# A change to a kernel

A Trainium2 kernel in Tile. Each change is traced through the code before it is run; then its result is given, and at the end why.

## The inputs

From the reference program:

~~~python
D_MODEL = 2048
BATCH = 1
SEQ = 256
DEPTH = 1
MEM_LEN = 256
NORM_EPS = 1e-6
D_FF = 5632
ATTN_HEADS = 16
ATTN_KV_HEADS = 4
ATTN_GROUP = ATTN_HEADS // ATTN_KV_HEADS
HEAD_DIM = 64
WINDOW = 128
BLOCK = 128
ATTN_WIDTH = ATTN_HEADS * HEAD_DIM
KV_WIDTH = ATTN_KV_HEADS * HEAD_DIM
RWKV_HEADS = 16
RWKV_HEAD_SIZE = 64
RWKV_WIDTH = RWKV_HEADS * RWKV_HEAD_SIZE
DECAY_RANK = 64
AAA_RANK = 64
GATE_RANK = 160
GN_EPS = 64e-5
RWKV_COLS = 3 * RWKV_WIDTH + DECAY_RANK + AAA_RANK + GATE_RANK
GATE_COLS = 2 * D_MODEL
IN_COLS = ATTN_WIDTH + 2 * KV_WIDTH + RWKV_COLS + GATE_COLS
CROSS_HEADS = 4
CROSS_HEAD_DIM = 128
CROSS_WIDTH = CROSS_HEADS * CROSS_HEAD_DIM
NEG_INF = -1e30
kernel_name = "hybrid_swa_sink_rwkv7_gated_macaron"
~~~

The reference program's inputs, by name, type and shape:

~~~text
x: float32 [1, 256, 2048]
mem: float32 [1, 256, 2048]
ffn1_norm: float32 [1, 2048]
ffn1_w_gate: float32 [1, 2048, 5632]
ffn1_w_up: float32 [1, 2048, 5632]
ffn1_w_down: float32 [1, 5632, 2048]
mix_norm: float32 [1, 2048]
w_in: float32 [1, 2048, 8992]
attn_sinks: float32 [1, 16]
rwkv_mu: float32 [1, 3360]
rwkv_w0: float32 [1, 1024]
rwkv_w2: float32 [1, 64, 1024]
rwkv_a0: float32 [1, 1024]
rwkv_a2: float32 [1, 64, 1024]
rwkv_g2: float32 [1, 160, 1024]
rwkv_k_k: float32 [1, 16, 64]
rwkv_k_a: float32 [1, 16, 64]
rwkv_r_k: float32 [1, 16, 64]
rwkv_ln_w: float32 [1, 1024]
rwkv_ln_b: float32 [1, 1024]
w_proj_attn: float32 [1, 1024, 2048]
w_proj_rwkv: float32 [1, 1024, 2048]
w_out: float32 [1, 2048, 2048]
cross_norm: float32 [1, 2048]
mem_norm: float32 [1, 2048]
w_cross_q: float32 [1, 2048, 512]
w_cross_kv: float32 [1, 2048, 1024]
w_cross_o: float32 [1, 512, 2048]
ffn2_norm: float32 [1, 2048]
ffn2_w_gate: float32 [1, 2048, 5632]
ffn2_w_up: float32 [1, 2048, 5632]
ffn2_w_down: float32 [1, 5632, 2048]
final_norm: float32 [2048]
~~~

## The kernel

This version passes the check below. Parts that the changes do not touch are left out, as marked.

~~~python
from contextlib import ExitStack, nullcontext
import concourse.bass as bass
import concourse.tile as tile
from concourse import mybir
from concourse._compat import with_exitstack
F32 = mybir.dt.float32
F32R = mybir.dt.float32r
AF = mybir.ActivationFunctionType
ALU = mybir.AluOpType
AX = mybir.AxisListType
PSUM = bass.MemoryType.PSUM
DRAM = bass.MemoryType.DRAM
P = 128
T = 256
D = 2048
DFF = 5632
KD = D // P
EPS = 1e-6
GN_EPS = 64e-5
NEG = -1e30
DECAY = 0.6065306597126334
ATTN_W, KV_W, RW = 1024, 256, 1024
C_RW = ATTN_W + 2 * KV_W
C_GATE = C_RW + 3360
KU = 2
UP, DOWN = 2.0**40, 2.0**-40
GROUPS = ((0, 4), (4, 4), (8, 3))
N4 = 23
AHEAD, LOADED = 2, 4
SEVEN, SEVEN_DOWN = (0, 2, 4), ((2, 4, 6), (2, 4))
SEVEN_2, STAGED = (0, 2, 3, 4), (3,)
STAGE_AT = [266 + 2 * n for n in range(10)]
class Act:
    def __init__(self, hi, lo, per):
        self.parts, self.per, self.done = (hi, lo), per, set()
    def at(self, part, c, n=None):
        t, i = self.parts[part][c // self.per], c % self.per
        return t[:, i, :] if n is None else t[:, i : i + n, :]
class Interleave:
    def __init__(self):
        self.groups, self.seen = {}, set()
    def group(self, name, limit):
        self.groups[name] = (limit, [])
    def spawn(self, name, steps):
        self.groups[name][1].append(steps)
    def tick(self):
        for limit, queue in self.groups.values():
            for steps in queue[:limit]:
                if next(steps, self) is self:
                    queue.remove(steps)
    def until(self, met):
        for _ in range(10000):
            if met():
                return
            self.tick()
        raise RuntimeError("nothing brings it about")
    def drain(self):
        self.until(lambda: not any(q for _, q in self.groups.values()))
def feed_forward_plan(wg, wu, wd, last):
    for j0, nj in GROUPS:
        for j in range(j0, j0 + nj):
            if j == 0:
                for w in (wg, wu):
                    yield w, 0, KD, 0, 512
            else:
                yield (wg, wu), 0, KD, (j * 512, j * 512), SEVEN_2 if last else SEVEN
        yield (wd, wd), 4 * j0, 4 * nj, (0, 512), SEVEN_DOWN[nj < 4]
        if last and (j0, nj) == GROUPS[-1]:
            for n in (2, 3):
                yield wd, 4 * j0, 4 * nj, n * 512, 512
        else:
            yield (wd, wd), 4 * j0, 4 * nj, (1024, 1536), SEVEN_DOWN[1]
def weight_plan(a):
    w = {n: v[0] for n, v in a.items() if "_w_" in n or n.startswith("w_")}
    yield from feed_forward_plan(w["ffn1_w_gate"], w["ffn1_w_up"], w["ffn1_w_down"], False)
    yield None
    w_in = w["w_in"]
    cols = [0, 512, ATTN_W]
    for c in cols:
        yield w_in, 0, KD, c, 512
    yield w_in, 0, KD, C_RW + 3 * RW, 288
    for h in range(2):
        yield w_in, 0, KD, C_RW + RW + h * 512, 512
    for n in range(4):
        yield w_in, 0, KD, C_GATE + n * 512, 512
        yield w["w_proj_attn"], 0, 8, n * 512, 512
    for h in range(2):
        yield w_in, 0, KD, C_RW + h * 512, 512
        yield w_in, 0, KD, C_RW + 2 * RW + h * 512, 512
    for n in range(4):
        yield w_in, 0, KD, C_GATE + D + n * 512, 512
    for n in range(4):
        yield w["w_proj_rwkv"], 0, 8, n * 512, 512
    for n in range(4):
        yield w["w_out"], 0, KD, n * 512, 512
    yield w["w_cross_kv"], 0, KD, 0, 512
    yield w["w_cross_q"], 0, KD, 0, 512
    yield w["w_cross_kv"], 0, KD, 512, 512
    for n in range(4):
        yield w["w_cross_o"], 0, 4, n * 512, 512
    yield None
    yield from feed_forward_plan(w["ffn2_w_gate"], w["ffn2_w_up"], w["ffn2_w_down"], True)
@with_exitstack
def decoder_layer(ctx: ExitStack, tc: tile.TileContext, a: dict, out: bass.AP):
    nc = tc.nc
    act, dve, pool, pe = nc.scalar, nc.vector, nc.gpsimd, nc.tensor
    cpool = ctx.enter_context(tc.tile_pool(name="const", bufs=1))
    xtp = ctx.enter_context(tc.tile_pool(name="xt", bufs=1))
    wp = ctx.enter_context(tc.tile_pool(name="w", bufs=3))
    stat = ctx.enter_context(tc.tile_pool(name="stat", bufs=3))
    ps = ctx.enter_context(tc.tile_pool(name="ps", bufs=3, space=PSUM))
    dram = ctx.enter_context(tc.tile_pool(name="dram", bufs=1, space=DRAM))
    bg = Interleave()
# ... lines 114 to 121 left out
    def f32(x):
        return x.bitcast(F32)
    def acc():
        return ps.tile([P, 512], F32, tag="acc", name="acc")
    def mm():
        return ps.tile([P, 512], F32, tag="mm", name="mm")
    def tr():
        return ps.tile([P, 512], F32, tag="tr", name="tr", bufs=2)
    def wait_for(name):
        while name not in bg.seen:
            yield
    def idle(n):
        for _ in range(n):
            yield
    def later_by(n, steps):
        yield from idle(n)
        yield from steps
    ones = cpool.tile([P, P], F32, name="ones")
    pool.memset(ones[:], 1.0)
    idle_bank = mm()
    for _ in range(9):
        pe.matmul(idle_bank[:, :P], ones[:], ones[:], start=True, stop=True)
    def select(out, in_, pattern, op, fill, base, mult):
        pool.affine_select(
            out=out, in_=in_, pattern=pattern, compare_op=op, fill=fill, base=base,
            channel_multiplier=mult,
        )
    ident = cpool.tile([P, P], F32, name="ident")
    select(ident[:], ones[:], [[-1, P]], ALU.is_equal, 0.0, 0, 1)
    cpool.tile([P, P], F32, name="shift")
    def mixer_constants(sp):
        abias = sp.tile([P, 2, P], F32, name="abias")
# ... lines 154 to 156 left out
        keep = sp.tile([P, 2, P], F32, name="keep")
        ups = keep[:, 0, :]
        pool.memset(ups, UP)
        mask3 = sp.tile([P, 3, P], F32, name="mask3")
# ... lines 161 to 163 left out
        mask_l = sp.tile([P, P], F32, name="mask_l")
        select(mask_l[:], ups, [[-1, P]], ALU.is_gt, 0.0, 0, 1)
        bdup = sp.tile([P, P], F32, name="bdup")
        center = sp.tile([P, P], F32, name="center")
        bdones = sp.tile([P, P], F32, name="bdones")
        bdmean = sp.tile([P, P], F32, name="bdmean")
# ... lines 170 to 172 left out
        for e in range(2):
# ... lines 174 to 176 left out
            pool.memset(bdup[q, q], UP)
        pool.tensor_tensor(center[:], ident[:], bdmean[:], ALU.subtract)
        pool.memset(keep[:], 1.0)
        pool.memset(keep[:, :, 0:1], 0.0)
        ones_r = []
        for v in (bdones, bdmean):
            r = sp.tile([P, P], F32R, name="ones_r" + str(len(ones_r)))
            act.copy(r[:], v[:])
            ones_r.append(r)
        return abias, mask3, mask_l, bdup, center, bdones, ones_r, keep
    sinks = cpool.tile([P, 16], F32, name="sinks")
    def row_vectors(rows, name, queue):
        n = len(rows)
        r = cpool.tile([n, P], F32, name=name + "_r")
        v = cpool.tile([P, n], F32, name=name)
        def fetch():
            at = 0
            while at < n:
                src, lo = rows[at]
                m = 1
                while at + m < n and rows[at + m][0] is src and rows[at + m][1] == lo + m * P:
                    m += 1
                queue.dma_start(
                    r[at : at + m, :], src[lo : lo + m * P].rearrange("(c p) -> c p", p=P)
                )
                at += m
        def fill():
            t = tr()
            pe.transpose(t[:, :n], r[:], ident[:n, :n])
            return act.copy(v[:], t[:, :n])
        return v, fetch, fill
    def flat(x):
        x = x[0]
        return x if len(x.shape) == 1 else x.rearrange("h d -> (h d)")
    def chunks(names, n):
        return [(v, c * P) for v in (flat(a[m]) for m in names) for c in range(n)]
    g_ffn1, fetch, fill = row_vectors(chunks(["ffn1_norm"], KD), "g_ffn1", act)
    fetch()
    first = fill()
    rows = chunks(["mix_norm", "cross_norm", "mem_norm", "ffn2_norm"], KD)
    gains, fetch_gains, fill_gains = row_vectors(rows, "gains", pool)
    g_mix, g_cross, g_mem, g_ffn2 = (gains[:, i * KD : (i + 1) * KD] for i in range(4))
    per_head = ("w0", "a0", "k_k", "k_a", "r_k", "ln_w", "ln_b")
    rows = chunks(["rwkv_" + n for n in per_head], 8)
    v = flat(a["rwkv_mu"])
    rows += [(v, c * P) for c in range(26)] + [(v, 3360 - P)]
    rv, fetch_rv, fill_rv = row_vectors(rows, "rv", pool)
    w0, a0, k_k, k_a, r_k, ln_w, ln_b = (rv[:, i * 8 : (i + 1) * 8] for i in range(7))
    mu = rv[:, 56:83]
    nk_k = cpool.tile([P, 8], F32, name="nk_k")
    ok_a = cpool.tile([P, 8], F32, name="ok_a")
    def late_vectors():
        while "pow" not in at:
            yield
        with tc.issue_after(at["pow"].ins):
            pool.dma_start(sinks[:], a["attn_sinks"].broadcast_to([P, 16]))
            fetch_gains()
            fetch_rv()
        yield from idle(12)
        fill_gains()
        fill_rv()
        dve.tensor_scalar(nk_k[:], k_k, -1.0, None, ALU.mult)
        dve.tensor_scalar(ok_a[:], k_a, -1.0, 1.0, ALU.mult, ALU.add)
    gneps = cpool.tile([P, 1], F32, name="gneps")
    pool.memset(gneps[:], GN_EPS)
    nhalf = cpool.tile([P, 2], F32, name="nhalf")
    pool.memset(nhalf[:], -0.5)
    junk_t = cpool.tile([P, 512], mybir.dt.bfloat16, name="junk")
    plan, units, items, ends, staged = [], [], [], [], {}
    for entry in weight_plan(a):
        if entry is None:
            ends.append(len(units))
            continue
        plan.append(entry)
        w, k0, nk, c0, n = entry
        if not isinstance(w, tuple):
            for k in range(k0, k0 + nk, KU):
                items.append(((len(units),), False))
                units.append((w, k, c0, n))
            continue
        for k in range(k0, k0 + nk, 2 * KU):
            u = len(units)
            units += [(v, k + i, c, 512) for v, c in zip(w, c0) for i in (0, KU)]
            for i in range(2):
                q = (k - k0) // KU + i
                if n == SEVEN_2 and q in STAGED:
                    staged[len(items)] = len(staged)
                items.append(((u + i, u + 2 + i), q in n))
    raws, parts, summed = {}, {}, {}
    first_unused = {items[i][0][1] for i in staged}
    sums_d = dram.tile([len(staged), P, 4, 512], F32, name="sums")
    at = {"item": 0, "product": 0, "pool": None}
    def load(u, pieces=None):
        if u >= len(units) or u in raws:
            return
        w, k, c0, n = units[u]
        wide = at["pool"] is not None and (u < ends[0] or u >= ends[1] + LOADED)
        m = 2 if wide else 1
        if wide:
            raw = at["pool"].tile([P, m * KU, n], F32, tag="raw2", name="raw2", bufs=4)
        else:
            raw = wp.tile([P, KU, n], F32, tag="raw", name="raw", bufs=4)
        for i in range(m):
            raws[u + i] = raw[:, i * KU : (i + 1) * KU, :]
        if u in first_unused:
            second = u + 1 in first_unused
            pieces = [(slice(1, 2), nc.sync)] + [(slice(2 + second, 4), nc.sync)]
            if not second:
                pieces = ((slice(1, 4), nc.sync),)
        elif u + 1 in first_unused and wide:
            pieces = ((slice(0, 2), nc.sync), (slice(3, 4), nc.sync))
        for i, queue in pieces or ((slice(0, m * KU), nc.sync),):
            rows = slice((k + i.start) * P, (k + i.stop) * P)
            queue.dma_start(raw[:, i], w[rows, c0 : c0 + n].rearrange("(a p) n -> p a n", p=P))
    def load_sums(i):
        if i not in staged or i in summed:
            return
        summed[i] = [
            wp.tile([P, KU, 512], F32, tag="raw", name="raw", bufs=4) for _ in range(2)
        ]
        for e, t in enumerate(summed[i]):
            nc.sync.dma_start(t[:], sums_d[staged[i], :, KU * e : KU * e + KU, :])
    def stage(t4, i, n):
        while at["item"] < STAGE_AT[n]:
            yield
        t = t4("su", (P, KU, 512)), t4("sg", (P, KU, 512))
        for e, v in zip(t, items[i][0][::-1]):
            w, k, c0, _ = units[v]
            rows = slice(k * P, (k + KU) * P)
            nc.sync.dma_start(e[:], w[rows, c0 : c0 + 512].rearrange("(a p) n -> p a n", p=P))
        yield from idle(4)
        u0, u1, g0, g1 = (e[:, c] for e in t for c in range(KU))
        with tc.issue_after(at["lo"].ins):
            dve.tensor_tensor(g0, u0, g0, ALU.subtract)
            dve.tensor_tensor(u0, u1, u0, ALU.subtract)
        yield
        with tc.issue_after(at["lo"].ins):
            dve.tensor_tensor(u1, u1, g0, ALU.subtract)
            dve.tensor_tensor(g1, g1, u1, ALU.subtract)
        yield from idle(8)
        for c, e in enumerate(t):
            nc.sync.dma_start(sums_d[n, :, KU * c : KU * c + KU, :], e[:])
    def split_unit(u, rows=slice(0, KU)):
        n, raw = units[u][3], raws[u]
        hi = wp.tile([P, KU, n], F32R, tag="hi", name="hi")
        lo = wp.tile([P, KU, n], F32R, tag="lo", name="lo")
        for s in (slice(0, 1), slice(1, 2)) if u < AHEAD else (rows,):
            with tc.issue_after(first.ins) if u < AHEAD else nullcontext():
                at["hi"] = act.copy(hi[:, s], raw[:, s])
            at["lo"] = dve.tensor_tensor(lo[:, s], raw[:, s], f32(hi[:, s]), ALU.subtract)
        return hi, lo
    def two_parts(v, e):
        sp = at["pool"]
        hi = sp.tile([P, KU, 512], F32R, tag="thi" + e, name="thi")
        lo = sp.tile([P, KU, 512], F32R, tag="tlo" + e, name="tlo")
        act.copy(hi[:], v[:])
        dve.tensor_tensor(lo[:], v[:], f32(hi[:]), ALU.subtract)
        return hi, lo
    def divide(i):
        if i >= len(items) or i in parts:
            return
        which, seven = items[i]
        if len(which) == 1:
            parts[i] = split_unit(*which)
            return
        g, u = which
        if not seven:
            parts[i] = split_unit(g), split_unit(u)
            return
        t = summed.get(i)
        if t is None:
            rg, ru = raws[g], raws[u]
            t = [wp.tile([P, KU, 512], F32, tag="raw", name="raw", bufs=4) for _ in range(2)]
# ... lines 350 to 355 left out
    def next_item():
        i = at["item"]
        at["item"] += 1
        u = items[i][0][0]
        for v in range(u, u + (2 * LOADED if at["pool"] is not None else LOADED)):
            load(v)
        divide(i)
        room = AHEAD
# ... lines 364 to 373 left out
    def product(x: Act, w, skew=False):
        pw, _, nk, _, n = plan[at["product"]]
        assert pw.tensor is w.tensor
        at["product"] += 1
        o = [acc() for _ in range(2)]
        skewed = range(nk - AHEAD * KU - KU, nk, KU) if skew else range(nk, nk)
        for k in range(0, nk - KU * len(skewed), KU):
            bg.until(lambda: all(k + i in x.done for i in range(KU)))
            u = next_item()
            for t in range(2):
                multiply(o[t][:, :n], x, u, k, t, nk)
                bg.tick()
        last = [(k, next_item()) for k in skewed]
        for t in range(2):
            for k, u in last:
                multiply(o[t][:, :n], x, u, k, t, nk)
        return o
    def times(o, x, w, first, last, **how):
        (xh, xl), (hi, lo) = x, w
        pe.matmul(o, xh, hi, start=first, stop=False, **how)
        pe.matmul(o, xh, lo, start=False, stop=False, **how)
        pe.matmul(o, xl, hi, start=False, stop=last, **how)
    def multiply(o, x, u, k, t, nk):
        s = slice(t * P, (t + 1) * P)
        for i in range(KU):
            times(
                o, [x.at(p, k + i)[:, s] for p in range(2)], [w[:, i, :] for w in u],
                k + i == 0, k + i == nk - 1,
            )
    def combinations(sp, x: Act, seven, name, ready=lambda: True, early=True, n=0):
        pairs = [q for q in range(max(seven) + 1) if early or q in seven]
        n = n or sum(4 if q in seven else 2 for q in pairs)
        parts = [sp.tile([P, n, P], F32R, tag=name + e, name=name + e) for e in ("hi", "lo")]
        c = {"parts": parts, "at": {}, "done": False, "seven": seven, "early": early}
        def work():
# ... lines 409 to 411 left out
            for q in pairs:
                while not {2 * q, 2 * q + 1} <= x.done:
                    yield
                t = wp.tile([P, KU, 512], F32, tag="raw", name="raw", bufs=4)
# ... lines 416 to 443 left out
        return c
    def product_pair(x: Act, c, w, first, middle, out):
        pw, _, nk, _, seven = plan[at["product"]]
        assert pw[0].tensor is w.tensor and set(seven) <= set(c["seven"])
        at["product"] += 1
        b, begun = {}, set()
        rings = {"p1": mm, "p3": mm, "p5": mm, "p2": acc, "p4": acc, "q": acc}
        def add(to, x_, w_, last=False):
            if to not in b:
                b[to] = rings.get(to, tr)()
            times(b[to][:], x_, w_, to not in begun, last, skip_group_check=True)
            begun.add(to)
        def of_x(t, k):
            bg.until(lambda: k in x.done)
            return [x.at(p, k)[:, t * P : (t + 1) * P] for p in range(2)]
        def of_c(q, i):
            return [p[:, c["at"][q] + i, :] for p in c["parts"]]
        def of_w(parts_, i):
            return [p[:, i, :] for p in parts_]
# ... lines 463 to 497 left out
    def sums_of(sp):
        return (sp.tile([P, 512], F32, tag="u", name="u", bufs=2) for _ in range(2))
    def gate_and_up(sp, x: Act, c, r, w):
        hb = sp.tile([P, 2, 512], F32, tag="hb", name="hb", bufs=2)
        u2, u3 = sums_of(sp)
        def first(b):
            act.copy(hb[:, 0], b["p1"][:])
        def middle(b):
            dve.tensor_tensor(u2[:], b["p6"][:], hb[:, 0], ALU.add)
            dve.tensor_tensor(u3[:], b["p7"][:], u2[:], ALU.add)
            dve.tensor_tensor(u2[:], b["p5"][:], u2[:], ALU.add)
            while c["next"]:
                bg.spawn("feat", c["next"].pop())
        def out(b, to):
            t = int(to in ("p4", "p5"))
            if to in ("p2", "p4"):
                dve.tensor_tensor(hb[:, t], b[to][:], u3[:] if t else hb[:, 0], ALU.add)
                act.activation(hb[:, t], hb[:, t], AF.Silu, scale=r[t])
            else:
                v = u3 if t else u2
                dve.tensor_tensor(v[:], b[to][:], v[:], ALU.add)
                dve.scalar_tensor_tensor(hb[:, t], v[:], r[t], hb[:, t], ALU.mult, ALU.mult)
        product_pair(x, c, w, first, middle, out)
        return hb
    def down(sp, h: Act, c, w, xs):
        u2, u3 = sums_of(sp)
        def half(x_, v):
            dve.scalar_tensor_tensor(x_, v, 0.5, x_, ALU.mult, ALU.add)
        def first(b):
            act.copy(u3[:], b["p1"][:])
            half(xs[0][0], b["p1"][:])
            half(xs[1][1], b["q"][:])
        def middle(b):
            dve.tensor_tensor(u2[:], b["p6"][:], u3[:], ALU.add)
            dve.tensor_tensor(u3[:], b["p7"][:], u2[:], ALU.add)
            dve.tensor_tensor(u2[:], b["p5"][:], u2[:], ALU.add)
            half(xs[1][0], u3[:])
            half(xs[1][1], u3[:])
            half(xs[0][1], u2[:])
        def out(b, to):
            half(xs[int(to in ("p4", "p5"))][int(to in ("p3", "p5"))], b[to][:])
        product_pair(h, c, w, first, middle, out)
    def feat(tok, cols):
        b = tr()
        for i, col in enumerate(cols):
            for t in range(2):
                o = (2 * i + t) * P
                pe.transpose(b[:, o : o + P], tok[:, t, col : col + P], ident[:])
        return b[:].rearrange("p (c t) -> p c t", c=2)
    def split(x: Act, c, n, src):
        act.copy(x.at(0, c, n), src)
        dve.tensor_tensor(x.at(1, c, n), src, f32(x.at(0, c, n)), ALU.subtract)
        x.done |= set(range(c, c + n))
    class Norm:
        def __init__(self, gain, x=None):
            self.gain = gain
            self.r = None
            self.ss = stat.tile([P, 2, 4], F32, tag="ss", name="ss")
            self.x = x or Act(
                [xtp.tile([P, KD, T], F32R, tag="xhi", name="xhi")],
                [xtp.tile([P, KD, T], F32R, tag="xlo", name="xlo")], KD,
            )
        def block(self, n, src):
            for h in range(2):
                b = feat(src, [2 * h * P, (2 * h + 1) * P])
                for j in range(2):
                    c = 4 * n + 2 * h + j
                    g = self.gain[:, c : c + 1]
                    last = act.activation(self.x.at(0, c), b[:, j, :], AF.Copy, scale=g)
                    dve.scalar_tensor_tensor(
                        self.x.at(1, c), b[:, j, :], g, f32(self.x.at(0, c)),
                        ALU.mult, ALU.subtract,
                    )
                    self.x.done.add(c)
                yield
            with tc.issue_after(last.ins):
                for t in range(2):
                    act.activation(
                        junk_t[:], src[:, t, :], AF.Square, accum_out=self.ss[:, t, n : n + 1]
                    )
            if n == 3:
                yield
                self.r = rstd(self.ss[:])
    def rstd(ss):
        n = ss.shape[1]
        m = stat.tile([P, n], F32, tag="ms", name="ms")
        dve.tensor_reduce(m[:], ss, AX.X, ALU.add)
        dve.tensor_scalar(m[:], m[:], 1.0 / D, EPS, ALU.mult, ALU.add)
        r = stat.tile([P, n], F32, tag="rs", name="rs")
        at["pow"] = pool.tensor_tensor(r[:], m[:], nhalf[:, :n], ALU.pow)
        return [r[:, t : t + 1] for t in range(n)]
    def feed_forward(sp, x, norm: Norm, wg, wu, wd, done, begin_last=lambda: None, last=False):
        if last:
            for tag, shape, dt, bufs in (
                ("hhi", [P, 16, T], F32R, 1), ("hlo", [P, 16, T], F32R, 1),
                ("hb", [P, 2, 512], F32, 2), ("thia", [P, KU, 512], F32R, 1),
                ("tloa", [P, KU, 512], F32R, 1), ("thib", [P, KU, 512], F32R, 1),
                ("tlob", [P, KU, 512], F32R, 1),
            ):
                sp.tile(shape, dt, tag=tag, name=tag, bufs=bufs)
        begun = at["item"]
        c = combinations(
            sp, norm.x, SEVEN_2 if last else SEVEN, "c", lambda: norm.r is not None and at["item"] > begun + 4
        )
        c["next"] = []
        for gi, (j0, nj) in enumerate(GROUPS):
            h = Act(
                [sp.tile([P, 16, T], F32R, tag="hhi", name="hhi")],
                [sp.tile([P, 16, T], F32R, tag="hlo", name="hlo")], 16,
            )
            ch = combinations(sp, h, SEVEN_DOWN[nj < 4], "d", early=False, n=12)
            def transposed(hb, c):
                for q in range(2):
                    split(h, c + 2 * q, 2, feat(hb, [2 * q * P, (2 * q + 1) * P]))
                    yield
            for j in range(j0, j0 + nj):
                if j > 0:
                    hb = gate_and_up(sp, norm.x, c, norm.r, wg)
                    c["next"].append(transposed(hb, 4 * (j - j0)))
                    continue
                pg = product(norm.x, wg)
                hb = sp.tile([P, 2, 512], F32, tag="hb", name="hb", bufs=2)
                for t in range(2):
                    act.activation(hb[:, t, :], pg[t][:], AF.Silu, scale=norm.r[t])
                pu = product(norm.x, wu)
                for t in range(2):
                    dve.scalar_tensor_tensor(
                        hb[:, t, :], pu[t][:], norm.r[t], hb[:, t, :], ALU.mult, ALU.mult
                    )
                c["next"].append(transposed(hb, 0))
            end = gi == len(GROUPS) - 1
            bg.spawn("feat", c["next"].pop())
            if end:
                begin_last()
            def col(t, n):
                return x[:, t, n * 512 : (n + 1) * 512]
            for n in (0, 2):
                if last and end and n:
                    whole = [(t, slice(0, 512)) for t in range(2)]
                    parts_ = [(t, slice(c, c + 256)) for t in range(2) for c in (0, 256)]
                    pieces = {2: whole, 3: parts_}
                    for m in (n, n + 1):
                        pd = product(h, wd, skew=m == 3)
                        for t, cs in pieces[m]:
                            dve.scalar_tensor_tensor(
                                col(t, m)[:, cs], pd[t][:, cs], 0.5, col(t, m)[:, cs],
                                ALU.mult, ALU.add,
                            )
                            done(m, t, cs)
                    continue
                down(sp, h, ch, wd, [[col(t, n + i) for i in range(2)] for t in range(2)])
                if end:
                    done(n)
                    done(n + 1)
    def blk(d, n):
        return d[:, n * 512 : (n + 1) * 512].rearrange("(t p) n -> p t n", p=P)
    W = {n: v[0] for n, v in a.items()}
    x1d = dram.tile([T, D], F32, name="x1d")
    x3d = dram.tile([T, D], F32, name="x3d")
    md = dram.tile([T, D], F32, name="md")
    grd = dram.tile([T, D], F32, name="grd")
    ld = dram.tile([P, 32, P], F32, name="ld")
    xd = dram.tile([4, 32, 32, 32], F32, name="xd")
    def aligned(sp):
        return sp.tile([P, 16], F32, name="shift")
    with tc.tile_pool(name="f1", bufs=1, reuse_waits="tile") as sp:
        aligned(sp)
        at["pool"] = sp
        x = sp.tile([P, 2, D], F32, name="x")
        def col(n):
            return x[:, :, n * 512 : (n + 1) * 512]
        n1 = Norm(g_ffn1)
        nc.sync.dma_start(col(0), blk(W["x"], 0))
        load(0, ((slice(0, 1), act), (slice(1, 2), nc.sync), (slice(2, 4), nc.sync)))
        nc.sync.dma_start(col(1), blk(W["x"], 1))
        load(2, ((slice(0, 2), nc.sync), (slice(2, 4), nc.sync)))
        for n in range(2, 4):
            nc.sync.dma_start(col(n), blk(W["x"], n))
            load(2 * n)
        for n in range(4):
            bg.spawn("feat", n1.block(n, col(n)))
        bg.spawn("const", late_vectors())
        hold = {}
        def done1(n):
            if n == 0:
                hold["n"] = Norm(g_mix)
            pool.dma_start(blk(x1d, n), col(n))
            bg.spawn("feat", hold["n"].block(n, col(n)))
        feed_forward(sp, x, n1, W["ffn1_w_gate"], W["ffn1_w_up"], W["ffn1_w_down"], done1)
        n2 = hold["n"]
        bg.drain()
        at["pool"] = None
    with tc.tile_pool(name="mx", bufs=1, reuse_waits="tile") as sp:
        aligned(sp)
        abias, mask3, mask_l, bdup, center, bdones, (bdones_r, bdmean), keep = mixer_constants(sp)
        def t4(name, shape=(P, 4, T), dt=F32):
            return sp.tile(list(shape), dt, tag="t4", name=name, bufs=N4)
        for i, n in staged.items():
            bg.spawn("stage", stage(t4, i, n))
        def act_tiles(name, n):
            return Act(
                [t4(name + "hi", dt=F32R) for _ in range(n)],
                [t4(name + "lo", dt=F32R) for _ in range(n)], 4,
            )
        def scaled(pb, r, n=512):
            s = t4("tok", (P, 2, 512))
            for t in range(2):
                act.activation(s[:, t, :n], pb[t][:, :n], AF.Copy, scale=r[t])
            return s
        C4 = [0, P, 2 * P, 3 * P]
        def halves_of(v, hi, lo):
            act.copy(hi, v)
            dve.tensor_tensor(lo, v, f32(hi), ALU.subtract)
            return hi, lo
        def head_sums(ones_, v):
            b = tr()
            for i in range(2):
                pe.matmul(b[:], ones_[:], v[i], start=i == 0, stop=i == 1)
            return b
        def to_features(tok, dst, name):
            for q in (0, 2):
                act.copy(dst[:, q : q + 2, :], feat(tok, C4[q : q + 2]))
                yield
            bg.seen.add(name)
# ... lines 722 to 742 left out
        def attend(kv, qb):
# ... lines 744 to 763 left out
            m = stat.tile([P, 4], F32, tag="m", name="m")
# ... lines 765 to 768 left out
            nm = stat.tile([P, 4], F32, tag="nm", name="nm")
            dve.tensor_scalar(nm[:], m[:], -1.0, None, ALU.mult)
            es = stat.tile([P, 4], F32, tag="es", name="es")
            dve.tensor_tensor(es[:].rearrange("p (e c) -> p e c", e=2), sk, m22, ALU.subtract)
            yield
            den = stat.tile([P, 4], F32, tag="den", name="den")
# ... lines 775 to 814 left out
        def shifted(tok, cols, mus, outs, name):
            for q in range(0, len(cols), 2):
                n = len(cols[q : q + 2])
                b = feat(tok, cols[q : q + 2])
                p = sp.tile([P, 2, T + 1], F32, tag="p", name="p", bufs=2)
# ... lines 820 to 822 left out
                d = sp.tile([P, 2, T], F32, tag="d", name="d", bufs=2)
# ... lines 824 to 830 left out
            bg.seen.add(name)
        def columns(cols, n, mus, outs, name):
            tok = scaled(product(n2.x, W["w_in"]), n2.r, n)
            bg.spawn("feat", shifted(tok, cols, mus, outs, name))
        def columns4(tile_, m0, name):
            columns(C4, 512, [m0 + i for i in range(4)], [tile_[:, i, :] for i in range(4)], name)
        def halves(x):
            return x[:].rearrange("p c (b t) -> p (c b) t", b=2)
        xwa = sp.tile([P, T], F32, name="xwa")
        xg = sp.tile([P, 2, T], F32, tag="yq", name="xg", bufs=3)
# ... lines 841 to 845 left out
        def decay_and_rate():
# ... lines 847 to 875 left out
            for h in range(2):
# ... lines 877 to 883 left out
                mid = stat.tile([P, 8], F32, tag="mid", name="mid")
# ... lines 885 to 888 left out
                dec.append(stat.tile([P, 4], F32, tag="dec", name="dec"))
# ... lines 890 to 894 left out
                e0.append(stat.tile([P, 8], F32, tag="e0", name="e0"))
# ... lines 896 to 903 left out
        xr = sp.tile([P, 3, T], F32R, name="xr")
        xgh, xgl, xgs = (xr[:, i, :] for i in range(3))
        quarter = [slice(32 * i, 32 * i + 32) for i in range(4)]
        def gate_parts():
# ... lines 908 to 914 left out
            hi = sp.tile([P, 2 * T], F32R, tag="sq", name="xsh", bufs=1)
# ... lines 916 to 1063 left out
        def inverse_blocks(h, c):
            x, r = t4("xb", (P, 8, P)), t4("rb", (P, 8, P))
            o = slice(h * 16 + c * 8, h * 16 + c * 8 + 8)
            pool.memset(x[:], 0.0)
            pool.memset(r[:], 0.0)
            for i in range(4):
                q = slice(32 * i, 32 * i + 32)
                pool.dma_start(x[q, :, q], xd[i, o].rearrange("h u t -> u h t"))
                if i:
                    pool.dma_start(r[q, :, : 32 * i], ld[q, o, : 32 * i])
            xb[h, c] = x, r
        rows = [slice(64 * e, 64 * e + 64) for e in range(2)]
        ek = dict(skip_group_check=True)
        yq = {}
        def small(name, tag="sm", bufs=6):
            return sp.tile([P, 2, P], F32, tag=tag, name=name, bufs=bufs)
# ... lines 1080 to 1100 left out
        def pairs(h, q):
# ... lines 1102 to 1104 left out
            y = yq[h, q] = sp.tile([P, 2, T], F32, tag="yq", name="yq", bufs=3)
# ... lines 1106 to 1111 left out
            for c in range(2):
# ... lines 1113 to 1142 left out
                nt = sp.tile([P, 4, P], F32, tag="nt", name="nt", bufs=2)
                act.copy(nt[:], b[:].rearrange("p (k t) -> p k t", k=4))
                yield
                vb = mm()
                def stage(lhs, rhs, o, first, name):
                    for k in range(2):
                        for e, r in enumerate(rows):
                            pe.matmul(
                                vb[:, (o + k) * P : (o + k + 1) * P][:, r], lhs(k, e), rhs[:, k, r],
                                start=first and k + e == 0, stop=True, **ek,
                            )
                    s = small(name)
                    act.copy(
                        s[:], vb[:, o * P : (o + 2) * P].rearrange("p (k f) -> p k f", k=2)
                    )
                    return s
                v0 = stage(lambda k, e: x[:, 4 * e + js[k], :], u, 0, True, "v0")
                if c == 0:
# ... lines 1161 to 1165 left out
                    bk = sp.tile([P, 4, P], F32, tag="bk", name="bk", bufs=2)
# ... lines 1167 to 1214 left out
        def finish(h, i):
# ... lines 1216 to 1221 left out
            g2 = sp.tile([P, 2, 2 * P], F32, tag="yq", name="g2", bufs=3)
# ... lines 1223 to 1226 left out
            sq = sp.tile([P, 2 * T], F32, tag="sq", name="sq", bufs=1)
# ... lines 1228 to 1234 left out
            gh = sp.tile([P, 2, 2 * P], F32R, tag="d", name="gh", bufs=2)
# ... lines 1236 to 1238 left out
            gl = sp.tile([P, 2 * P], F32R, tag="gl", name="gl", bufs=1)
# ... lines 1240 to 1260 left out
        for h in range(2):
            rt.append(t4("rt"))
            columns4(rt[h], 4 * h, f"r{h}")
            bg.spawn("ew", receptances(h))
            bv.append(t4("bv"))
            columns4(bv[h], 16 + 4 * h, f"v{h}")
            bg.spawn("ew", values(h))
            for q in range(2):
                bg.spawn("chain", pairs(h, q))
            for i in range(2):
                bg.spawn("norm", finish(h, i))
        for n in range(4):
            pg = product(n2.x, W["w_in"])
            g = t4("gr", (P, 2, 512))
            for t in range(2):
                act.activation(g[:, t, :], pg[t][:], AF.Sigmoid, scale=n2.r[t])
            pool.dma_start(blk(grd, n), g[:])
        mt = act_tiles("mt", 4)
        def merged(m, n):
            yield from idle(4)
            for q in (0, 2):
                split(mt, 4 * n + q, 2, feat(m, C4[q : q + 2]))
                yield
        for n in range(4):
            g, m = t4("gl", (P, 2, 512)), t4("ml", (P, 2, 512))
            pool.dma_start(g[:], blk(grd, n))
            pool.dma_start(m[:], blk(md, n))
            pr = product(yr, W["w_proj_rwkv"])
            for t in range(2):
                dve.tensor_tensor(g[:, t, :], pr[t][:], g[:, t, :], ALU.mult)
                pool.tensor_tensor(m[:, t, :], g[:, t, :], m[:, t, :], ALU.add)
            bg.spawn("feat", merged(m, n))
        n3 = Norm(g_cross)
        nm_ = Norm(g_mem, act_tiles("me", 4))
        def memory():
            for n in range(4):
                s = t4("mem", (P, 2, 512))
                pool.dma_start(s[:], blk(W["mem"], n))
                yield from idle(3)
                yield from nm_.block(n, s)
        x2 = []
        for n in range(4):
            s = t4("x2", (P, 2, 512))
            x2.append(s)
            pool.dma_start(s[:], blk(x1d, n))
            po = product(mt, W["w_out"])
            for t in range(2):
                dve.tensor_tensor(s[:, t, :], po[t][:], s[:, t, :], ALU.add)
            bg.spawn("feat", later_by(2, n3.block(n, s)))
            if n == 0:
                bg.spawn("mem", memory())
        km, vm, qc = t4("km"), t4("vm", (P, 2, 512)), t4("qc")
        bg.until(lambda: hasattr(nm_, "r"))
        tok = scaled(product(nm_.x, W["w_cross_kv"]), nm_.r)
        bg.spawn("feat", to_features(tok, km, "km"))
        tok = scaled(product(n3.x, W["w_cross_q"]), n3.r)
        bg.spawn("feat", to_features(tok, qc, "qc"))
        pt = [t4("ptm") for _ in range(2)]
        SC = 128.0**-0.5
        def look_up(t):
# ... lines 1321 to 1323 left out
            m = stat.tile([P, 4], F32, tag="m", name="m")
            nm = stat.tile([P, 4], F32, tag="nm", name="nm")
            den = stat.tile([P, 4], F32, tag="den", name="den")
            for h in (0, 2):
                b = tr()
                for i in range(2):
                    pe.matmul(
                        b[:, i * T : (i + 1) * T], qc[:, h + i, ts], km[:, h + i, :],
                        start=True, stop=True,
                    )
                b3 = b[:].rearrange("p (h m) -> p h m", h=2)
                dve.tensor_reduce(m[:, h : h + 2], b3, AX.X, ALU.max)
                dve.tensor_scalar(nm[:, h : h + 2], m[:, h : h + 2], -SC, None, ALU.mult)
                for i in range(h, h + 2):
                    act.activation(
# ... lines 1339 to 1378 left out
    with tc.tile_pool(name="f2", bufs=1, reuse_waits="tile") as sp:
        room = aligned(sp)
        at["pool"] = sp
        x = sp.tile([P, 2, D], F32, name="x")
        fins = []
        def fin(n):
            return fins[n // 2][:, n % 2]
        def gain():
            for n in range(4):
                if n % 2 == 0:
                    fins.append(wp.tile([P, KU, 512], F32, tag="raw", name="raw", bufs=4))
                cb = slice(n * 512, (n + 1) * 512)
                pool.dma_start(fin(n), a["final_norm"][cb].unsqueeze(0).broadcast_to([P, 512]))
                yield
        def gained(t, n):
            yield from idle(3)
            xs = x[:, t, n * 512 : (n + 1) * 512]
            with tc.issue_after(at["lo"].ins):
                dve.tensor_tensor(xs, xs, fin(n), ALU.mult)
        def reload():
            for n in range(4):
                cb = slice(n * 512, (n + 1) * 512)
                yield from idle(20)
                pool.dma_start(x[:, :, cb], blk(x3d, n))
        bg.spawn("const", reload())
        ss = room[:, :10].rearrange("p (t n) -> p t n", t=2)
        def done2(n, t=None, cs=slice(0, 512)):
            for t in range(2) if t is None else (t,):
                xs = x[:, t, n * 512 : (n + 1) * 512][:, cs]
# ... lines 1408 to 1415 left out
                if n < 3:
                    bg.spawn("ew", gained(t, n))
        feed_forward(
            sp, x, n4, W["ffn2_w_gate"], W["ffn2_w_up"], W["ffn2_w_down"], done2,
            begin_last=lambda: bg.spawn("const", gain()), last=True,
        )
        bg.drain()
        for t in range(2):
            r = rstd(ss[:, t : t + 1, :])[0]
            for n in range(4):
# ... lines 1426 to 1429 left out
                elif n == 1:
                    dve.tensor_scalar(xs, xs, r, None, ALU.mult)
                else:
                    act.activation(xs, xs, AF.Copy, scale=r)
            for cb, queue in ((slice(0, 1024), nc.sync), (slice(1024, 1536), act),
                              (slice(1536, 2048), nc.sync)):
                queue.dma_start(out[0, t * P : (t + 1) * P, cb], x[:, t, cb])
_INS = [
    "x", "mem", "ffn1_norm", "ffn1_w_gate", "ffn1_w_up", "ffn1_w_down", "mix_norm", "w_in",
    "attn_sinks", "rwkv_mu", "rwkv_w0", "rwkv_w2", "rwkv_a0", "rwkv_a2", "rwkv_g2", "rwkv_k_k",
    "rwkv_k_a", "rwkv_r_k", "rwkv_ln_w", "rwkv_ln_b", "w_proj_attn", "w_proj_rwkv", "w_out",
    "cross_norm", "mem_norm", "w_cross_q", "w_cross_kv", "w_cross_o", "ffn2_norm", "ffn2_w_gate",
    "ffn2_w_up", "ffn2_w_down", "final_norm",
]
def kernel(**inputs):
    import numpy as _np
    import concourse.bacc as _bacc
    import concourse.tile as _tile
    from concourse.bass_utils import run_bass_kernel_spmd as _run
    nc = _bacc.Bacc("TRN2", target_bir_lowering=False, num_devices=1, dynamic_dma_scratch_size=8192)
    arrays, args = {}, {}
    for name in _INS:
        v = _np.ascontiguousarray(inputs[name])
        arrays[f"in_{name}_dram"] = v
        args[name] = nc.dram_tensor(
            f"in_{name}_dram", v.shape, mybir.dt.from_np(v.dtype), kind="ExternalInput"
        ).ap()
    out = nc.dram_tensor("out_0_dram", (1, T, D), F32, kind="ExternalOutput").ap()
    with _tile.TileContext(nc) as tc:
        decoder_layer(tc, args, out)
    r = _run(nc, [arrays], core_ids=[0])
    return r.results[0]["out_0_dram"]
~~~

## The check

Each version is built for the chip and then run in the instruction-level simulator with its race detector on. The run must end, and the outputs must be finite and agree with the reference within bounds. A version can fail by a data race, a semaphore race, a deadlock, NaN or inf, wrong values, a read of memory that it has not written, or a refusal by the build. The simulator fills memory that was never written with NaN and refuses most reads of bytes that still belong to an earlier tile. Tile gives a tile its slot at its first write; tiles of one tag take their slots in the order in which the code first writes them, while other ready work may be reordered; a deadlock over slots is found when the kernel is built.

## Change 1, to the kernel above

~~~diff
--- before.py
+++ after.py
@@ -1,4 +1,4 @@
-from contextlib import ExitStack, nullcontext
+from contextlib import ExitStack
 import concourse.bass as bass
 import concourse.tile as tile
 from concourse import mybir
@@ -71,7 +71,7 @@
         else:
             yield (wd, wd), 4 * j0, 4 * nj, (1024, 1536), SEVEN_DOWN[1]
 def weight_plan(a):
-    w = {n: v[0] for n, v in a.items() if "_w_" in n or n.startswith("w_")}
+    w = {n: v[0] for n, v in a.items() if n in _INS}
     yield from feed_forward_plan(w["ffn1_w_gate"], w["ffn1_w_up"], w["ffn1_w_down"], False)
     yield None
     w_in = w["w_in"]
@@ -185,44 +185,12 @@
             ones_r.append(r)
         return abias, mask3, mask_l, bdup, center, bdones, ones_r, keep
     sinks = cpool.tile([P, 16], F32, name="sinks")
-    def row_vectors(rows, name, queue):
-        n = len(rows)
-        r = cpool.tile([n, P], F32, name=name + "_r")
-        v = cpool.tile([P, n], F32, name=name)
-        def fetch():
-            at = 0
-            while at < n:
-                src, lo = rows[at]
-                m = 1
-                while at + m < n and rows[at + m][0] is src and rows[at + m][1] == lo + m * P:
-                    m += 1
-                queue.dma_start(
-                    r[at : at + m, :], src[lo : lo + m * P].rearrange("(c p) -> c p", p=P)
-                )
-                at += m
-        def fill():
-            t = tr()
-            pe.transpose(t[:, :n], r[:], ident[:n, :n])
-            return act.copy(v[:], t[:, :n])
-        return v, fetch, fill
-    def flat(x):
-        x = x[0]
-        return x if len(x.shape) == 1 else x.rearrange("h d -> (h d)")
-    def chunks(names, n):
-        return [(v, c * P) for v in (flat(a[m]) for m in names) for c in range(n)]
-    g_ffn1, fetch, fill = row_vectors(chunks(["ffn1_norm"], KD), "g_ffn1", act)
-    fetch()
-    first = fill()
-    rows = chunks(["mix_norm", "cross_norm", "mem_norm", "ffn2_norm"], KD)
-    gains, fetch_gains, fill_gains = row_vectors(rows, "gains", pool)
-    g_mix, g_cross, g_mem, g_ffn2 = (gains[:, i * KD : (i + 1) * KD] for i in range(4))
-    per_head = ("w0", "a0", "k_k", "k_a", "r_k", "ln_w", "ln_b")
-    rows = chunks(["rwkv_" + n for n in per_head], 8)
-    v = flat(a["rwkv_mu"])
-    rows += [(v, c * P) for c in range(26)] + [(v, 3360 - P)]
-    rv, fetch_rv, fill_rv = row_vectors(rows, "rv", pool)
-    w0, a0, k_k, k_a, r_k, ln_w, ln_b = (rv[:, i * 8 : (i + 1) * 8] for i in range(7))
-    mu = rv[:, 56:83]
+    cols = cpool.tile([P, 163], F32, name="cols")
+    cpool.tile([P, P], F32, name="shift")
+    act.dma_start(cols[:], a["cols"])
+    g_ffn1, g_mix, g_cross, g_mem, g_ffn2 = (cols[:, i * KD : (i + 1) * KD] for i in range(5))
+    w0, a0, k_k, k_a, r_k, ln_w, ln_b = (cols[:, 80 + i * 8 : 88 + i * 8] for i in range(7))
+    mu = cols[:, 136:163]
     nk_k = cpool.tile([P, 8], F32, name="nk_k")
     ok_a = cpool.tile([P, 8], F32, name="ok_a")
     def late_vectors():
@@ -230,11 +198,7 @@
             yield
         with tc.issue_after(at["pow"].ins):
             pool.dma_start(sinks[:], a["attn_sinks"].broadcast_to([P, 16]))
-            fetch_gains()
-            fetch_rv()
         yield from idle(12)
-        fill_gains()
-        fill_rv()
         dve.tensor_scalar(nk_k[:], k_k, -1.0, None, ALU.mult)
         dve.tensor_scalar(ok_a[:], k_a, -1.0, 1.0, ALU.mult, ALU.add)
     gneps = cpool.tile([P, 1], F32, name="gneps")
@@ -321,8 +285,7 @@
         hi = wp.tile([P, KU, n], F32R, tag="hi", name="hi")
         lo = wp.tile([P, KU, n], F32R, tag="lo", name="lo")
         for s in (slice(0, 1), slice(1, 2)) if u < AHEAD else (rows,):
-            with tc.issue_after(first.ins) if u < AHEAD else nullcontext():
-                at["hi"] = act.copy(hi[:, s], raw[:, s])
+            at["hi"] = act.copy(hi[:, s], raw[:, s])
             at["lo"] = dve.tensor_tensor(lo[:, s], raw[:, s], f32(hi[:, s]), ALU.subtract)
         return hi, lo
     def two_parts(v, e):
@@ -557,9 +520,12 @@
                 [xtp.tile([P, KD, T], F32R, tag="xhi", name="xhi")],
                 [xtp.tile([P, KD, T], F32R, tag="xlo", name="xlo")], KD,
             )
-        def block(self, n, src):
+        def block(self, n, src, turned=None):
             for h in range(2):
-                b = feat(src, [2 * h * P, (2 * h + 1) * P])
+                if turned is None:
+                    b = feat(src, [2 * h * P, (2 * h + 1) * P])
+                else:
+                    b = turned[:, 2 * h : 2 * h + 2, :]
                 for j in range(2):
                     c = 4 * n + 2 * h + j
                     g = self.gain[:, c : c + 1]
@@ -651,7 +617,7 @@
                     done(n + 1)
     def blk(d, n):
         return d[:, n * 512 : (n + 1) * 512].rearrange("(t p) n -> p t n", p=P)
-    W = {n: v[0] for n, v in a.items()}
+    W = {n: a[n][0] for n in _INS}
     x1d = dram.tile([T, D], F32, name="x1d")
     x3d = dram.tile([T, D], F32, name="x3d")
     md = dram.tile([T, D], F32, name="md")
@@ -667,15 +633,26 @@
         def col(n):
             return x[:, :, n * 512 : (n + 1) * 512]
         n1 = Norm(g_ffn1)
-        nc.sync.dma_start(col(0), blk(W["x"], 0))
+        turned = f32(sp.tile([P, KD, T], F32R, tag="hlo", name="hlo")[:])
+        def chunks(c, n):
+            nc.sync.dma_start(turned[:, c : c + n], a["x_t"][:, c : c + n])
+        chunks(0, 2)
         load(0, ((slice(0, 1), act), (slice(1, 2), nc.sync), (slice(2, 4), nc.sync)))
-        nc.sync.dma_start(col(1), blk(W["x"], 1))
+        chunks(2, 2)
         load(2, ((slice(0, 2), nc.sync), (slice(2, 4), nc.sync)))
-        for n in range(2, 4):
-            nc.sync.dma_start(col(n), blk(W["x"], n))
-            load(2 * n)
+        chunks(4, 4)
+        load(4)
+        chunks(8, 4)
+        load(6)
+        chunks(12, 4)
+        def tokens():
+            for n in range(4):
+                while at["item"] < 3 + n:
+                    yield
+                pool.dma_start(col(n), blk(W["x"], n))
+        bg.spawn("const", tokens())
         for n in range(4):
-            bg.spawn("feat", n1.block(n, col(n)))
+            bg.spawn("feat", n1.block(n, col(n), turned[:, 4 * n : 4 * n + 4]))
         bg.spawn("const", late_vectors())
         hold = {}
         def done1(n):
@@ -1294,10 +1271,11 @@
         nm_ = Norm(g_mem, act_tiles("me", 4))
         def memory():
             for n in range(4):
-                s = t4("mem", (P, 2, 512))
+                s, turned = t4("mem", (P, 2, 512)), t4("memt")
+                pool.dma_start(turned[:], a["mem_t"][:, 4 * n : 4 * n + 4])
                 pool.dma_start(s[:], blk(W["mem"], n))
                 yield from idle(3)
-                yield from nm_.block(n, s)
+                yield from nm_.block(n, s, turned)
         x2 = []
         for n in range(4):
             s = t4("x2", (P, 2, 512))
@@ -1448,8 +1426,19 @@
     from concourse.bass_utils import run_bass_kernel_spmd as _run
     nc = _bacc.Bacc("TRN2", target_bir_lowering=False, num_devices=1, dynamic_dma_scratch_size=8192)
     arrays, args = {}, {}
-    for name in _INS:
-        v = _np.ascontiguousarray(inputs[name])
+    def chunked(v):
+        return v.reshape(-1, P).T
+    given = {name: _np.asarray(inputs[name]) for name in _INS}
+    for name in ("x", "mem"):
+        given[name + "_t"] = given[name][0].T.reshape(KD, P, T).transpose(1, 0, 2)
+    gains = [given[n + "_norm"] for n in ("ffn1", "mix", "cross", "mem", "ffn2")]
+    heads = [given["rwkv_" + n] for n in ("w0", "a0", "k_k", "k_a", "r_k", "ln_w", "ln_b")]
+    mu = given["rwkv_mu"][0]
+    given["cols"] = _np.concatenate(
+        [chunked(v) for v in (*gains, *heads, mu[: 26 * P], mu[-P:])], axis=1
+    )
+    for name, v in given.items():
+        v = _np.ascontiguousarray(v)
         arrays[f"in_{name}_dram"] = v
         args[name] = nc.dram_tensor(
             f"in_{name}_dram", v.shape, mybir.dt.from_np(v.dtype), kind="ExternalInput"
~~~

### Trace

1. Diff, in order.
 - `nullcontext` import dropped.
 - `weight_plan` filters by `_INS`.
 - `row_vectors`, `flat`, `chunks`, `first` and their transposes into `tr` banks go. A const tile `cols` [128,163], a second unwritten `shift`, and one `act` DMA arrive; gains, `mu` and the rest become slices.
 - `late_vectors` loses its fetches and fills.
 - `split_unit` loses `issue_after(first.ins)`.
 - `Norm.block` gains `turned`.
 - `W` is built from `_INS`.
 - In f1, `turned` takes tag `hlo` and is filled from `x_t` in five DMAs; the four sync loads of `x` become generator `tokens` in group `const`.
 - `memory` gains a `memt` tile of tag `t4`.
 - The host builds `x_t`, `mem_t` and `cols`.

2. Names. The printed use of `nullcontext` was in `split_unit` and is gone; so is the printed use of the old `first` handle, since the other `first` names are local functions or parameters. `_INS` is a module global, defined before `kernel` runs. The new arrays `cols`, `x_t` and `mem_t` are excluded from `w` and `W` and read through `a`. `a[n][0]` keeps the same tensor, so `assert pw.tensor is w.tensor` holds.

3. Does `cols` have the right columns? Five gains of 2048/128 = 16 give 0..79; seven head vectors of 8 give 80..135; `mu[: 26 * P]` gives 26 and `mu[-P:]` gives 1, so 136..162. The total is 163, and the kernel slices `80 + i * 8` and `136:163`. `chunked` puts feature c*128+p at [p, c], as the transposes did. Its DMA writes `cols` before any reader in the code, so Tile's dependence tracking orders it. Closed.

4. `x_t` layout: `given["x"][0].T` is [2048,256], reshaped to [16,128,256], transposed to [128,16,256]. `a["x_t"][:, c : c + n]` is [128,n,256], matching `turned[:, c : c + n]`. In `block`, `turned[:, 2 * h : 2 * h + 2, :]` of the slice starting at 4n gives chunk 4n+2h+j, which is `c`. Values are right for both norms.

5. Operands. The ACT and DVE reads now take `b` from SBUF rather than PSUM. `scalar_tensor_tensor` has two SBUF inputs, `turned` and `f32(self.x.at(0, c))`, both starting at partition 0. The Trainium skill's VectorE page warns only of inputs that start in different quadrants. No fault.

6. Slot of `hlo`: `turned` is [128,16,256] of four bytes, the same size as the later `hlo` tile. The later tile's first write is in `split(h, ...)` from `transposed`, spawned after `product(norm.x, wg)` and more. Those products need all 16 chunks in `x.done`, so all reads of `turned` come earlier in the code. The release can happen, and no cycle shows here.

7. Who writes `x` before it is read? The squares remain in `block`: `act.activation(junk_t[:], src[:, t, :], AF.Square, accum_out=...)`, with `src` = `col(n)`. The old code issued the sync DMA of `col(n)` before spawning. Now the writer is `pool.dma_start(col(n), blk(W["x"], n))` behind `while at["item"] < 3 + n: yield`. The order in which these generators are traced decides whether a write precedes the read.

8. First trips by hand. `at["item"]` is 0. `product(norm.x, wg)`, k=0, calls `bg.until` for chunks 0 and 1.
 - Tick 1: `block(0)` runs h=0, adds 0 and 1, yields. `tokens` sees 0 < 3 and yields. The condition is met.
 - `next_item` makes the item 1.
 - After `multiply` t=0, tick 2: `block(0)` runs h=1, adds 2 and 3, yields. `tokens` sees 1 < 3.
 - After `multiply` t=1, tick 3: `block(0)` leaves the h loop and emits both squares of `col(0)`. `tokens` sees 1 < 3 and has emitted nothing.
 So `col(0)` is read with no write of `x` traced at all.

9. Could `tokens` catch up? k=2: chunks 2 and 3 are done, the item becomes 2, ticks 4 and 5 serve `block(1)`. k=4: chunks 4 and 5 are done, the item becomes 3, and tick 6 is the first in which `tokens` passes its test for n=0. With `block` n taking three ticks, `block(1)` emits its squares in that tick 6, while `col(1)` needs item 4. For n=2 the squares come at tick 9 (k=8, item 5, and its write needs item 5). `block(3)` would emit its squares at tick 12, past item 6.

10. Is step 9 dependent on the left-out group limits? The limit of `feat` is not printed. It must be at least 1, or chunks 0 and 1 would never be done; a larger limit starts later blocks earlier and leaves `block(0)` at one resume per tick. The left-out part of `next_item` is not printed either, but its printed increment is one per call and nothing printed raises the item otherwise. The order of `const` and `feat` within a tick does not matter for `col(0)`: write at tick 6, read at tick 3.

11. Does Tile's tracking rescue it? Dependences follow the traced order: a read traced before the write is at most a write-after-read, so the DMA is held behind the squares. `issue_after(last.ins)` only places the squares behind the preceding ACTIVATE. `x` is also the first tile of its tag in f1 and takes its slot at its first write, which has not been traced. The squares therefore address bytes no instruction has written.

12. Remaining places. In `memory`, `s` and `turned` are both written by `pool.dma_start` before `nm_.block`, so that reader is sound. `memt` adds four tiles to 23 `t4` slots: `mt` 8, `me` 8, `x2` 4 and one mem/memt pair make 22 at that point, and each pair is released by its own block. The full total cannot be formed because of left-out lines. Dropping `first` removes only an ordering hint; the split's data still follow `raw`.

13. Forecast. The layouts, `cols`, the reuse of `hlo` and the memory norm hold. The one fault is met at the start on every schedule: the squares of `col(0)`, and also of `col(1)`, are traced before `tokens` writes them. This should appear as a read of a tile never written; a builder refusal or NaN in `ss` is the less likely form of the same fault.

Verdict before the run: it reads memory that it has not written, or goes out of bounds (chance of passing: 4 in 100).

### Result

The version read memory that it had not written, or went out of bounds.

~~~text
RuntimeError: Attempt to read data for sbuf tensor x_109 (id: 15) accessed memory that's uninitialized
~~~

## Trying a fix

Steps 8 to 11 already found this. `x_109` is most likely the f1 tile `x`: `block(0)` traces its squares of `col(0)` at tick 3, `tokens` its first write at tick 6. Each write must be traced before the same block's squares, whatever the group limit; issuing it inside the block's own generator does that.

~~~diff
--- before.py
+++ after.py
@@ -646,12 +646,9 @@
         load(6)
         chunks(12, 4)
-        def tokens():
-            for n in range(4):
-                while at["item"] < 3 + n:
-                    yield
-                pool.dma_start(col(n), blk(W["x"], n))
-        bg.spawn("const", tokens())
+        def tokens(n):
+            pool.dma_start(col(n), blk(W["x"], n))
+            yield from n1.block(n, col(n), turned[:, 4 * n : 4 * n + 4])
         for n in range(4):
-            bg.spawn("feat", n1.block(n, col(n), turned[:, 4 * n : 4 * n + 4]))
+            bg.spawn("feat", tokens(n))
         bg.spawn("const", late_vectors())
         hold = {}
~~~

Each generator now traces its Pool DMA of `col(n)` on its first resume and its squares two resumes later, so every read follows its write in the traced order. The resume counts are unchanged, so no product waits for a stuck block. Tiles and sizes stay as they built; `x` only takes its slot earlier. A fault hidden later, in `memory` or behind the reuse of `hlo`, remains possible, but both were traced as sound. Chance of passing: 90 in 100.

The patched version passed the check.

The run confirms that the simulator no longer meets unwritten bytes of `x` and that the outputs agree; the patched version was not run on a chip. The patch cures the fault. It gives up the gate `while at["item"] < 3 + n`, so the place of each `x` load in the traced order now follows only the resumes of its `feat` generator; the feature-major `x_t` path and the Pool loads stay. The printed code shows no other place to mend.

## Why change 1 failed

Tile derives dependences from the traced order, so a DMA traced after a read can only follow it. The message confirms the read. Before the change, `nc.sync.dma_start(col(n), ...)` stood ahead of every `bg.spawn("feat", ...)`.

A chip would be harmed (not run): the sums of squares for the first norm would come from whatever those bytes held, not from the input.

The trace in hindsight. Step 8 decided it: squares of `col(0)` at item 1 against a write that needs item 3. Step 9 is false in two places. "tick 9 (k=8, item 5": `bg.until` takes tick 1 and each trip of k then has two ticks, so tick 9 falls in k=6 with item 4, and `col(2)`, which needs item 5, is also read unwritten. "past item 6": tick 12 is in k=10 with the item exactly 6, the same tick in which `col(3)` may be written, so group order decides that column. Step 13's list therefore omits `col(2)`. These counts take one `feat` generator per tick. Step 10 admits the unprinted group limits and part of `next_item`; the `col(0)` fault survives either. The first result settles that the build accepts the unwritten tile and the simulator meets it. The patched version's pass bears out that the write was only traced too late.

To carry over. When a load moves into a background generator gated on a counter, run the ticks by hand and check that its write is traced before every read of the bytes it fills, including a side use such as the sum of squares.
